# A change to a kernel

A Trainium2 kernel in raw Bass. Each change is traced through the code before it is run; then its result is given, and at the end why.

## The inputs

From the reference program:

~~~python
D_MODEL = 1024
BATCH = 1
SEQ = 256
DEPTH = 2
HEAD_DIM = 64
N_HEADS = D_MODEL // HEAD_DIM
N_KV_HEADS = 4
GROUP = N_HEADS // N_KV_HEADS
ROPE_THETA = 10000.0
RMS_EPS = 1e-6
NEG_INF = -1e30
POS_INF = 1e30
IDX_HEADS = 8
IDX_DIM = HEAD_DIM
DSA_TOPK = 256
DSA_Q_BLOCK = 128
CMP_LEN = 32
CMP_STRIDE = 16
CMP_HIDDEN = 256
SLC_LEN = 64
SLC_TOPN = 16
WINDOW = 512
NSA_Q_BLOCK = 64
N_NSA_BRANCH = 3
D_FF = 256 * ((8 * D_MODEL // 3 + 255) // 256)
N_EXPERTS = 8
TOP_K_EXPERTS = 2
D_FF_EXPERT = 7 * D_MODEL // 2
N_A_LAYERS = max(1, DEPTH // 2)
N_B_LAYERS = DEPTH - N_A_LAYERS
N_DENSE_LAYERS = (DEPTH + 1) // 2
N_MOE_LAYERS = DEPTH // 2
A_WIDTHS = (N_HEADS * HEAD_DIM, N_KV_HEADS * HEAD_DIM, N_KV_HEADS * HEAD_DIM, IDX_HEADS * IDX_DIM, IDX_DIM, IDX_HEADS)
A_IN = sum(A_WIDTHS)
B_IN = N_HEADS * HEAD_DIM + N_NSA_BRANCH * N_HEADS
KV_WIDTH = 2 * N_NSA_BRANCH * N_KV_HEADS * HEAD_DIM
F32 = jnp.float32
DEPTH_2 = 1
GRID_W = 64
CTX_LEN = 256
D_MIX = D_MODEL
def setup_inputs(seed=0):
    out = dict(first_inputs(seed))
    for name, value in second_inputs(seed + 1).items():
        if name != "x":
            out[name + "_2"] = value
    return out
def setup_inputs(seed=0):
    import zlib
    import numpy as np
    out = dict(_drawn_inputs(seed))
    spreads = {}
    factors = {'kv_gain': 3.488,
     'b_kv_ada': 8.0,
     'g_post_ffn_2': 4.748,
     'conv_b_2': 8.0,
     'mlstm_skip_2': 3.585,
     'b_router_group_2': 2.72,
     'b_router_expert_2': 8.0}
    for name, (base, spread) in spreads.items():
        noise = np.random.default_rng([zlib.crc32(name.encode()), seed]).standard_normal(out[name].shape)
        drawn = base * np.exp(spread * noise) if base else spread * noise
        out[name] = jnp.asarray(drawn.astype(out[name].dtype))
    for name, factor in factors.items():
        out[name] = (out[name] * factor).astype(out[name].dtype)
    return out
~~~

## The kernel

This version passes the check below. Parts that the changes do not touch are left out, as marked.

~~~python
import math
from contextlib import ExitStack
import numpy as np
import concourse.bass as bass
from concourse import mybir
F32 = mybir.dt.float32
I32 = mybir.dt.int32
ACT = mybir.ActivationFunctionType
ALU = mybir.AluOpType
AX = mybir.AxisListType.X
P = 128
D = 1024
KT = D // P
# ... lines 14 to 39 left out
PACK = [
# ... lines 41 to 43 left out
    ("before", P), ("iota", 96), ("part", 1),
    ("attn_gain", 2 * KT), ("ffn_gain", 2 * KT), ("kv_gain", KT), ("final_gain", KT),
    ("g_pre_mix", KT), ("g_post_mix", KT), ("g_pre_ffn", KT), ("g_post_ffn", KT),
    ("b_ada", 96), ("b_kv_ada", 16), ("b_ada_2", 48), ("c", KT), ("c2", KT * 2),
# ... lines 48 to 60 left out
def program(nc, A, out):
    with ExitStack() as ctx:
# ... lines 63 to 74 left out
        hT = sb("hT", [P, KT, T])
        uT = sb("uT", [P, KT, T])
# ... lines 77 to 88 left out
        psum = ctx.enter_context(nc.psum_tensor("psum", [P, 8, 512], F32))
        def pk(name, *dims):
            o, w = OFF[name]
            ap = pack[:, o:o + w]
            if dims:
                ap = ap.rearrange(f"p (a b) -> p a b", a=dims[0])
            return ap
        def ar(o, n):
            return arena[:, o:o + n]
# ... lines 98 to 140 left out
        act2 = uT.rearrange("p a n -> p (a n)").rearrange("p (a n) -> p a n", a=4)
# ... lines 142 to 161 left out
        class Mix:
            def __init__(self, tag, E, F, N, U, nslot, tab):
# ... lines 164 to 175 left out
                flat = uT.rearrange("p a n -> p (a n)")
# ... lines 177 to 184 left out
                return 2 if self.CH * self.U % 2 and c == 0 else 1
        mix = [Mix("m1", E1, F1, 96, 1, 7, posi[:, 0:64]), Mix("m2", E2, F2, 96, 1, 3, posi[:, 64:128])]
        by_token = sq.rearrange("p a n -> p (a n)").rearrange("p (t n) -> p t n", t=NT)
        res = sem("results")
        act_took = sem("act_took"); dve_took = sem("dve_took")
        vec = sem("vector_steps")
        consts = sem("consts_ready")
        s_cact = sem("c_activated")
        s_hT = sem("h_ready")
        s_ang = sem("angles_ready"); s_trig = sem("trig_ready")
        s_sq = sem("squares_ready"); s_norm = sem("normed"); s_part = sem("blocks_scaled")
        s_sqc = sem("context_squares"); s_normc = sem("context_normed")
        s_rope = sem("roped")
        s_relused = sem("relu_used")
        s_scored = sem("scored"); s_exp = sem("exponentials"); s_prob = sem("probs_normed")
        s_pv = sem("pv_done"); s_otook = sem("heads_taken")
        s_mod = sem("mods_ready")
        s_g = sem("gate_done"); s_u = sem("up_done"); s_sg = sem("silu_done")
        s_hid = sem("hidden_ready"); s_dn = sem("down_done"); s_y = sem("y_taken")
        s_xb = sem("windows_ready")
        s_top = sem("top_found"); s_e = sem("top_exponential"); s_lg = sem("gates_by_token")
        s_a = sem("choices_ready"); s_tab = sem("tables_ready")
        s_fin = sem("final_rows")
        s_ctxT = sem("context_ready"); s_pad = sem("pads_zero"); s_blk = sem("blocks_ready")
        s_conv = sem("convolved"); s_act2 = sem("conv_activated")
        s_soft = sem("log_sigmoid_in"); s_softd = sem("log_sigmoid_out"); s_rows = sem("gate_rows_in")
        s_decay = sem("context_decays"); s_lat = sem("latent_rows_ready"); s_kw = sem("keys_weighted")
        s_max = sem("row_maxima"); s_gcol = sem("gate_columns_in"); s_gcold = sem("gate_columns_out")
        s_pexp = sem("gate_exponentials"); s_sm = sem("gated_scores"); s_var = sem("variances")
        s_std = sem("deviations"); s_hn = sem("heads_normed"); s_m = sem("mlstm_ready"); s_p2 = sem("pack2_in")
        ones = onesk
        ident = pk("ident")
        stream, state = [], {"slot": 0}
        landed = [0] * NSLOT
        place, freed = {}, {}
        def add(name, src, a, b, rel=None, slot=None):
            if slot is None:
                slot = state["slot"]
                state["slot"] = (slot + 1) % NSLOT
            landed[slot] += 1
            place[name] = (slot, 16 * landed[slot], a, b)
            freed[name] = rel
            stream.append((name, src))
        def kcols(w, c0, c1):
# ... lines 229 to 239 stand in the diff
        for n in range(2):
            add_cols(f"wout.{n}", A["a_w_out"][0], 512 * n, 512 * n + 512)
        def add_ffn(tag, wg, wu, wd, F, half, behind):
            for c in range(-(-F // 512)):
                f0, f1 = 512 * c, min(512 * c + 512, F)
                end = half + -(-f1 // 256)
                add_cols(f"{tag}.g{c}", wg, f0, f1, rel=(s_g, end))
                add_cols(f"{tag}.u{c}", wu, f0, f1, rel=(s_u, end))
                for n, w, k in (behind[c] if c < len(behind) else ()):
                    add_cols(f"{n}.{k}", w, 512 * k, 512 * k + 512)
                add(f"{tag}.d{c}", wd[f0:f1, :].rearrange("(k p) n -> p k n", p=P), (f1 - f0) // P, D,
                    rel=(s_dn, end))
        add_ffn("ffn", A["ffn_w_gate"][0], A["ffn_w_up"][0], A["ffn_w_down"][0], D_FF, 0, batches)
        HALVES0 = D_FF // 256
        for n in range(3):
            add_cols(f"wkv.{n}", A["w_kv"], 512 * n, 512 * n + 512)
        for n, w in (("w1k", "cmp_w1_k"), ("w1v", "cmp_w1_v")):
            add(n, A[w].rearrange("(k p) n -> p k n", p=P), 16, 256)
        for n, (c0, c1) in enumerate(((0, 512), (512, 1024), (1024, 1072))):
            add_cols(f"wq.{n}", A["b_w_q"][0], c0, c1)
        for c in range(12):
            add_cols(f"ada2.{c}", A["w_ada_2"][0], 512 * c, 512 * c + 512)
        for n in range(2):
            add_cols(f"bout.{n}", A["b_w_out"][0], 512 * n, 512 * n + 512)
        BEFORE_MOE1 = len(stream)
        SLOT1 = state["slot"]
        for j in range(7):
            mix[0].slots.append((SLOT1 + j) % NSLOT if j < 6 else NSLOT)
        AFTER_MOE1 = len(stream)
        add("ctx2", A["ctx_2"][0].rearrange("(t p) n -> p t n", p=P), NT, D)
        for n in range(3):
            add_cols(f"win2.{n}", A["w_in_2"][0], 512 * n, 512 * n + 512)
        for n in range(2):
            add_cols(f"out2.{n}", A["w_out_2"][0], 512 * n, 512 * n + 512)
        mix[1].slots = [(state["slot"] + i) % NSLOT for i in range(3)]
        def slot_view(slot, a, b):
            v = ring[:, slot, :] if slot < NSLOT else slot7
            return v[:, 0:a * b].rearrange("p (a b) -> p a b", a=a)
        def tile_chunk(m, u, c, r):
            M = mix[m]
            if m == 0:
                n = 3 * c + r
                return M.slots[n % 7], n % 7, 3, n // 7 + 1
            return M.slots[3 * u + r], 3 * u + r, 1, 1
        for n, nm in enumerate([f"ada0.{c}" for c in range(12)] + [f"{n}.{c}" for n, _, c in ada_rest]):
            freed[nm] = (s_acc, n + 1)
        jobs = []
        taken = {"A": 0, "V": 0}
        took_sem = {"A": act_took, "V": dve_took}
        seen = {"A": 0, "V": 0}
        mark = {}
        def open_job(pe, label, who):
            n = len(jobs)
            if n >= len(RR):
                _, w, k = jobs[n - len(RR)]
                pe.wait_ge(took_sem[w], k)
            taken[who] += 1
            jobs.append((label, who, taken[who]))
            mark.setdefault(label, []).append((took_sem[who], taken[who]))
            return psum[:, RR[n % len(RR)], :], mark[label][-1]
        def next_job(eng, label, who):
            n = [i for i, j in enumerate(jobs) if j[1] == who][seen[who]]
            assert jobs[n][0] == label, (jobs[n], label)
            seen[who] += 1
            eng.wait_ge(res, n + 1)
            return psum[:, RR[n % len(RR)], :]
        def b3(ap, a):
            return ap.rearrange("p (a n) -> p a n", a=a)
        def bc(ap, a):
            return ap.rearrange("p (a n) -> p a n", a=1).to_broadcast([ap.shape[0], a, ap.shape[1]])
        ATT = {"dsa": 32, "nsa": 96}
        att_base = {"dsa": 0, "nsa": 32}
        def att_units(kind):
            if kind == "dsa":
                return [(h, t, 0, P * (t + 1)) for h in range(NH) for t in range(NT)]
            return [(h, t, b, NCMP if b == 0 else P * (t + 1)) for h in range(NH) for t in range(NT) for b in range(3)]
        cw = ar(3072, 1024).rearrange("p (i g n) -> p i g n", i=2, g=4)
        abv = ar(1024, 2048).rearrange("p (t c g n) -> p t c g n", t=2, c=2, g=4)
        M_SCALE = DH ** -0.5
        def srange(j, t):
            return (0, P * (t + 1)) if j < MH else (P * t, T)
        def mlstm_units():
            return [(j, t) for j in range(8) for t in range(NT)]
        def M(i):
            return mods[:, KT * i:KT * i + KT]
        def M2(i, which):
            return mods[:, 112:208].rearrange("p (a w) -> p a w", w=2)[:, KT * i:KT * i + KT, which]
# ... lines 327 to 333 stand in the diff
        @block.tensor
        def _(pe):
            def chunk(name):
                slot, val, a, b = place[name]
                pe.wait_ge(land[slot], val)
                return ring[:, slot, 0:a * b].rearrange("p (a b) -> p a b", a=a)
            def column_sums(n, acc, base):
                pe.wait_ge(s_acc, n)
                for j in range(4):
                    mm = pe.matmul(psum[:, 0, base + j:base + j + 1], acc[:, P * j:P * j + P], ones[:, 0:1],
                                   start=True, stop=True)
                mm.then_inc(s_sums, 1)
            def ada2_step(s):
                c, k = s // KT, s % KT
                if c < 12:
                    if k == 0:
                        ada2_step.w = chunk(f"ada2.{c}")
                        if c >= 2:
                            pe.wait_ge(s_rowc, c - 1)
                    r = HD * (c % 2)
                    mm = pe.matmul(psum[r:r + 2, 0, :], c2[:, k, :], ada2_step.w[:, k, :], start=(k == 0), stop=(k == KT - 1),
                                   skip_group_check=True)
                    if k == KT - 1:
                        mm.then_inc(s_row, 1)
                        freed[f"ada2.{c}"] = (s_row, c + 1)
                if s >= 10 and (s - 10) % KT == 0:
                    c = (s - 10) // KT
                    r = HD * (c % 2)
                    b, _ = open_job(pe, "acol", "V")
                    pe.wait_ge(s_rowc, c + 1)
                    for j in range(4):
                        mm = pe.transpose(b[:, 2 * j:2 * j + 2], tmp[r:r + 2, 0, P * j:P * j + P], ident[r:r + 2, r:r + 2])
                    mm.then_inc(res, 1)
            def norm():
                b, _ = open_job(pe, "ms", "A")
                norm.n += 1
                pe.wait_ge(s_sq, norm.n)
                for k in range(KT):
                    mm = pe.matmul(b[:, 0:T], ones[:], sq[:, k, :], start=(k == 0), stop=(k == KT - 1))
                mm.then_inc(res, 1)
            norm.n = 0
            def proj(label, who, wt, c0, nblk, X, rows=P, last=False, kt=KT):
                b, took = open_job(pe, label, who)
                for j in range(nblk):
                    for k in range(kt):
# ... lines 379 to 390 left out
            def frees(name):
                freed[name] = (res, len(jobs))
# ... lines 393 to 511 left out
            def routing(m, X):
# ... lines 513 to 522 left out
                pe.matmul(b[:, 0:E], pk("before"), a[:, 0, :], start=True, stop=True)
                pe.matmul(b[:, E:2 * E], pk("before"), a[:, 1, :], start=True, stop=False)
# ... lines 525 to 564 left out
                pe.wait_ge(*mark["byt"][-1])
                gather()
                last = pe.value_load(M.tab[0:1, TABLE:TABLE + 1], min_val=0, max_val=TABLE - 2)
                with pe.Fori(0, last + 1) as q:
                    for u in range(U):
                        for c in range(CH):
                            n = CH * u + c
                            w = chunk_of(q, u, c, 0)
                            if c == 0:
                                pe.wait_ge(M.xgA, q * U + (u + 1))
                                pe.wait_ge(M.xgV, q * U + (u + 1))
                            else:
                                pe.wait_ge(M.sg, q * (CH * U) + n)
                            for f in range(4):
                                for k in range(KT):
                                    mm = pe.matmul(psum[:, 0, N * f:N * f + N], w[:, k, P * f:P * f + P], M.xg[:, k, :],
                                                   start=(k == 0), stop=(k == KT - 1), skip_group_check=True)
                            mm.then_inc(M.g, 1)
                            w = chunk_of(q, u, c, 1)
                            if c > 0:
                                pe.wait_ge(M.hid, q * (CH * U) + (n + 2))
                            for f in range(4):
                                for k in range(KT):
                                    mm = pe.matmul(psum[:, 1, N * f:N * f + N], w[:, k, P * f:P * f + P], M.xg[:, k, :],
                                                   start=(k == 0), stop=(k == KT - 1), skip_group_check=True)
                            mm.then_inc(M.u, 1)
                            if c == 0:
                                pe.wait_ge(M.yA, q * U + (u + 1))
                                pe.wait_ge(M.yV, q * U + (u + 1))
                                pe.wait_ge(M.selg, q * U + (u + 1))
                                scatter()
                            else:
                                down(q, u, c - 1)
                            if c == CH - 1:
                                pe.wait_ge(M.sel, q * U + (u + 2))
                                pe.wait_ge(M.hid, q * (CH * U) + (n + 3))
                                gather()
                                down(q, u, c)
                done = last * U + (U + 1)
                pe.wait_ge(M.yA, done)
                pe.wait_ge(M.yV, done)
                pe.wait_ge(M.selg, done)
                scatter()
            pe.wait_ge(s_pack, 16)
            pe.wait_ge(consts, 1)
# ... lines 610 to 616 stand in the diff
            w = chunk("win.0")
            proj("raw", "A", w, 0, 2, uT)
            proj("raw", "A", w, 256, 2, uT)
            frees("win.0")
            rope_unit("pair", 0)
            w = chunk("win.1")
            proj("raw", "A", w, 0, 2, uT)
            rope_unit("pair", 1)
            proj("raw", "A", w, 256, 2, uT)
            frees("win.1")
            rope_unit("pair", 2)
            w = chunk("win.2")
            proj("raw", "A", w, 0, 2, uT)
            rope_unit("pair", 3)
            tokproj("v", "A", w, 256, 256, uT)
            frees("win.2")
            rope_unit("dup", 4)
            w = chunk("win.3")
            proj("raw", "A", w, 0, 2, uT)
            rope_unit("pair", 5)
            proj("raw", "A", w, 256, 2, uT)
            frees("win.3")
            rope_unit("pair", 6)
            w = chunk("win.4")
            proj("raw", "A", w, 0, 1, uT, rows=HD)
# ... lines 642 to 647 stand in the diff
                for h in range(IDX_H):
                    b, _ = open_job(pe, "I", "A")
                    r = (h % 2) * HD
                    pe.matmul(b[:, 0:L], iqT[r:r + HD, h // 2, P * t:P * t + P], ikd[r:r + HD, 0:L],
                              start=True, stop=True).then_inc(res, 1)
            pe.wait_ge(*mark["v"][0])
            attention("dsa", [lambda r, g, L: kd[r:r + HD, 0, g, 0:L]],
                      [lambda w, j, g: vt[0:w, 0, j, HD * g:HD * g + HD]])
            pe.wait_ge(s_otook, 8)
            for n in range(2):
# ... lines 658 to 669 stand in the diff
            norm()
            pe.wait_ge(s_norm, 3)
            w = chunk("wkv.0")
            proj("raw", "A", w, 0, 2, uk)
            proj("raw", "A", w, 256, 2, uk)
            frees("wkv.0")
            rope_unit("dup", 8)
            w = chunk("wkv.1")
            proj("raw", "A", w, 0, 2, uk)
            rope_unit("vdup", 9)
            tokproj("v", "A", w, 256, 256, uk)
            frees("wkv.1")
            rope_unit("dup", 10)
            w = chunk("wkv.2")
            proj("raw", "A", w, 0, 2, uk)
            tokproj("v", "A", w, 256, 256, uk)
            frees("wkv.2")
            rope_unit("dup", 11)
            for n, nm in enumerate(("w1k", "w1v")):
                w = chunk(nm)
                b, _ = open_job(pe, "w1", "A")
                pe.wait_ge(s_xb, n + 1)
                for cb in range(2):
                    for j in range(16):
                        mm = pe.matmul(b[:, 60 * cb:60 * cb + 60], w[:, j, P * cb:P * cb + P], xb[:, j, :, :],
                                       start=(j == 0), stop=(j == 15))
                mm.then_inc(res, 1)
                frees(nm)
            w2k, w2v = pk("w2k", 2), pk("w2v", 2)
            pe.wait_ge(*mark["w1"][1])
            b, _ = open_job(pe, "kc", "V")
            for cb in range(2):
                mm = pe.matmul(b[:, 0:60], w2k[:, cb, :], hid60[:, 0, cb, :], start=(cb == 0), stop=(cb == 1))
            mm.then_inc(res, 1)
            b, _ = open_job(pe, "vc", "V")
            for g in range(NKV):
                for cb in range(2):
                    mm = pe.matmul(b[0:NCMP, HD * g:HD * g + HD], hid60[:, 1, cb, NCMP * g:NCMP * g + NCMP],
                                   w2v[:, cb, :], start=(cb == 0), stop=(cb == 1))
            mm.then_inc(res, 1)
            w = chunk("wq.0")
            proj("raw", "A", w, 0, 2, uT)
            proj("raw", "A", w, 256, 2, uT)
            frees("wq.0")
            rope_unit("pair", 12)
            w = chunk("wq.1")
            proj("raw", "A", w, 0, 2, uT)
            rope_unit("pair", 13)
            proj("raw", "A", w, 256, 2, uT)
            frees("wq.1")
            rope_unit("pair", 14)
            w = chunk("wq.2")
            tokproj("gates", "A", w, 0, 48, uT)
            frees("wq.2")
# ... lines 724 to 733 left out
            for n in range(2):
# ... lines 735 to 737 left out
                frees(f"bout.{n}")
            norm()
            pe.wait_ge(s_norm, 4)
            router(uT, "router", E1)
            routing(0, uT)
# ... lines 743 to 753 left out
            frees("ctx2")
            norm()
# ... lines 756 to 760 left out
            norm()
# ... lines 762 to 764 left out
            for j in range(MH):
                b, _ = open_job(pe, "xm", "A")
                for sgm, X in enumerate((uT, ctxT)):
# ... lines 768 to 771 left out
            frees("win2.0")
            for n, label in ((1, "z"), (2, "uf")):
                w = chunk(f"win2.{n}")
                proj(label, "A", w, 0, 2, uT)
                proj(label, "A", w, 256, 2, uT)
                frees(f"win2.{n}")
# ... lines 778 to 895 left out
            for hp in range(2):
                b, _ = open_job(pe, "hT", "V")
# ... lines 898 to 903 left out
            for n in range(2):
                w = chunk(f"out2.{n}")
                for i in range(2):
                    b, _ = open_job(pe, "y", "A")
                    for jj in range(2):
                        for k in range(KT):
                            X = sq[:, k, :] if k < 4 else uf[:, k - 4, :]
# ... lines 911 to 913 left out
                frees(f"out2.{n}")
            norm()
            norm()
            pe.wait_ge(s_norm, 8)
            router(uT, "router2", 20)
            routing(1, uT)
# ... lines 920 to 923 left out
            norm()
            pe.wait_ge(s_hT, 8)
            for t in range(NT):
                for g in range(2):
                    b, _ = open_job(pe, "oT", "V")
                    for k in range(4):
                        mm = pe.transpose(b[:, P * k:P * k + P], hT[:, 4 * g + k, P * t:P * t + P], ident)
                    mm.then_inc(res, 1)
        @block.scalar
        def _(act):
# ... lines 934 to 936 left out
            def norm(X, ready):
                act.wait_ge(*ready)
                if norm.n:
                    act.wait_ge(s_norm, norm.n)
                norm.n += 1
                act.activation(sq[:], X[:], ACT.Square).then_inc(s_sq, 1)
                b = next_job(act, "ms", "A")
                act.activation(root[:], b[:, 0:T], ACT.Sqrt, bias=epsc[:, 0:1]).then_inc(act_took, 1)
            norm.n = 0
# ... lines 946 to 1030 left out
            norm(hT, (s_hT, 1))
            shift(uT, M(0), s_norm)
# ... lines 1033 to 1049 left out
            norm(hT, (s_hT, 2))
            shift(uT, M(3), s_norm)
            silu(0, HALVES0)
            norm(hT, (s_hT, 3))
            shift(uk, M(12))
            shift(uT, M(6), s_norm)
# ... lines 1056 to 1070 left out
            norm(hT, (s_hT, 4))
            shift(uT, M(9), s_norm)
# ... lines 1073 to 1078 left out
            norm(hT, (s_hT, 5))
# ... lines 1080 to 1083 left out
            norm(hT, (s_hT, 6))
            shift(ctxT, M2(0, 1), s_normc)
            shift(uT, M2(0, 0), s_norm)
# ... lines 1087 to 1146 left out
            norm(yT, mark["y"][3])
            norm(hT, (s_hT, 7))
            shift(uT, M2(3, 0), s_norm)
# ... lines 1150 to 1156 left out
            norm(yT, (s_y, 3))
        @block.vector
        def _(dve):
            count = {}
            def V(ins, s=None):
                s = s or vec
                count[s] = count.get(s, 0) + 1
                ins.then_inc(s, 1)
                dve.wait_ge(s, count[s])
            def N(ins, s):
                count[s] = count.get(s, 0) + 1
                ins.then_inc(s, 1)
            tt, ts, stt = dve.tensor_tensor, dve.tensor_scalar, dve.scalar_tensor_tensor
            def scaled(dst, X, g, r):
                for k in range(KT):
                    stt(dst[:, k, :], X[:, k, :], g[:, k:k + 1], r, ALU.mult, ALU.mult).then_inc(s_part, 1)
            def norm(n, X, outs):
                dve.wait_ge(*mark["ms"][n])
                V(dve.reciprocal(rstd[:], root[:]))
                for dst, g in outs:
                    scaled(dst, X, g, rstd[:])
                count[s_norm] = count.get(s_norm, 0) + 1
            def mods_from(n, chunks, src0, w, bias, rep):
                dve.wait_ge(s_sums, chunks)
                o = psum[:, 0, src0:src0 + w].rearrange("p (a b) -> p a b", b=rep)
                m = mods[:, src0:src0 + w].rearrange("p (a b) -> p a b", b=rep)
                V(stt(m, o, float(D), bias.rearrange("p (a b) -> p a b", b=1).to_broadcast([P, w // rep, rep]), ALU.mult, ALU.add), s_mod)
            def weigh(name, acc):
                slot, val, a, b = place[name]
                dve.wait_ge(land[slot], val)
                w = slot_view(slot, a, b)
                V(ts(acc, w[:, 0, :], cact[:, 0:1], None, ALU.mult))
                for k in range(1, KT):
                    V(stt(acc, w[:, k, :], cact[:, k:k + 1], acc, ALU.mult, ALU.add), s_acc if k == KT - 1 else None)
            def gain(dst, scale, g):
                V(stt(dst, scale, 1.0, g, ALU.add, ALU.mult))
            def G(i):
                return gsc[:, KT * i:KT * i + KT]
            def rope_pair(dst, src, src_ready, n=2):
                b = next_job(dve, "rot", "V")
                dve.wait_ge(*src_ready)
                V(tt(b3(tmp[:, 0], 2), b3(b, 2), bc(trig[:, 1, :], 2), ALU.mult), dve_took)
                V(tt(b3(tmp[:, 1], 2), src, bc(trig[:, 0, :], 2), ALU.mult))
                return tt(dst, b3(tmp[:, 0], 2), b3(tmp[:, 1], 2), ALU.add)
            def rope_dup(dst, names=("dup", "rotdup"), n=2):
                b = next_job(dve, names[0], "V")
                w = n * T
                V(tt(b3(tmp[:, 1, 0:w], n), b3(b[:, 0:w], n), bc(trig[:, 0, :], n), ALU.mult), dve_took)
# ... lines 1205 to 1212 stand in the diff
                          ALU.mult, ALU.add), dve_took)
                dve.sem_inc(s_hT, 1)
            def ada2_columns(c):
                b = next_job(dve, "acol", "V")
                m = mods[:, 112 + 8 * c:120 + 8 * c].rearrange("p (a b) -> p a b", b=2)
                bias = pk("b_ada_2")[:, 4 * c:4 * c + 4].rearrange("p (a b) -> p a b", b=1).to_broadcast([P, 4, 2])
                V(tt(m, b[:, 0:8].rearrange("p (a b) -> p a b", b=2), bias, ALU.add), dve_took)
            def attention(kind, masks, gate=None):
                units, base = att_units(kind), att_base[kind]
                for s in range(len(units) + 1):
                    if s < len(units):
                        h, t, br, L = units[s]
                        b = next_job(dve, "S", "V")
                        V(stt(score[:, s % 3, 0:L], b[:, 0:L], SCALE, masks[br][:, t, 0:L], ALU.mult, ALU.add), dve_took)
                        V(dve.tensor_reduce(nmx[:, s % 4:s % 4 + 1], score[:, s % 3, 0:L], AX, ALU.max, negate=True), s_scored)
                    if kind == "nsa" and s >= 10 and (s - 10) % KT == 0:
                        ada2_columns((s - 10) // KT)
                    if s >= 1:
                        u = s - 1
                        h, t, br, L = units[u]
                        dve.wait_ge(s_exp, base + u + 1)
                        r = rinv[:, u % 4:u % 4 + 1]
                        V(dve.reciprocal(r, rsum[:, u % 4:u % 4 + 1]))
                        if gate is not None:
                            V(tt(r, r, gate[:, t, 3 * h + br:3 * h + br + 1], ALU.mult))
                        p = prob[:, u % 3, 0:L]
                        if kind == "nsa" and br == 0:
                            V(stt(p, p, r, pk("cmp01", NT)[:, t, :], ALU.mult, ALU.mult), s_prob)
                        else:
                            V(ts(p, p, r, None, ALU.mult), s_prob)
            def ffn_static(half, n):
                for h in range(n):
                    dve.wait_ge(s_sg, half + h + 1)
                    dve.wait_ge(s_u, half + h + 1)
                    if half + h >= 2:
                        dve.wait_ge(s_dn, half + h - 1)
                    N(tt(hid[:, h % 2], sg[:, h % 2], b3(psum[:, 2 + h % 2, :], 2), ALU.mult), s_hid)
                    if h % 2 == 0 and h // 2 < len(batches):
                        for name, _, c in batches[h // 2]:
                            weigh(f"{name}.{c}", acc1(ffn_static.n))
                            ffn_static.n += 1
            ffn_static.n = 1
            def mixture(m):
                M = mix[m]
# ... lines 1257 to 1311 left out
            def add_sums(gate):
                for j in range(KT):
                    ins = stt(hT[:, j, :], psum[:, 4 + j // 2, T * (j % 2):T * (j % 2) + T], gate[:, j:j + 1], hT[:, j, :],
# ... lines 1315 to 1343 left out
                V(tt(p2, p1, small[:, 5:7, 0:1], ALU.mult))
                b = next_job(dve, "rank", "V")
                rkc = small[:, 7:10, 16:16 + E]
                V(ts(rkc, b[:, 0:3 * E].rearrange("p (a n) -> p a n", a=3), float(D), None, ALU.mult), dve_took)
                cnt, tiles, incl, base = rkc[:, 2, :], small[:, 4, 0:E], small[:, 4, 16:16 + E], small[:, 4, 32:32 + E]
                one = small[:, 6, 0:E]
                V(ts(tiles, cnt, float(N), 1.0, ALU.is_gt, ALU.add))
                for j in range(2, M.tiles_max):
                    V(stt(tiles, cnt, float(N * j), tiles, ALU.is_gt, ALU.add))
                V(dve.memset(one, 1.0))
                V(dve.tensor_tensor_scan(incl, one, tiles, 0.0, ALU.mult, ALU.add))
                V(tt(base, incl, tiles, ALU.subtract))
                V(ts(base, base, float(N), None, ALU.mult))
                V(tt(rkc[:, 0:2, :], rkc[:, 0:2, :], bc(base, NT), ALU.add))
                for i, oh in enumerate((oh1, oh2)):
                    V(tt(w, rkc[:, 0:2, :], oh, ALU.mult))
                    V(dve.tensor_reduce(cols3(54 + 2 * i), w, AX, ALU.add), s_lg if i else None)
                table, less, iota = small[:, 5, 16:48], small[:, 6, 16:48], pk("iota")[:, 0:TABLE]
                V(ts(table, iota, incl[:, 0:1], None, ALU.is_ge))
                for e in range(1, E):
                    V(stt(table, iota, incl[:, e:e + 1], table, ALU.is_ge, ALU.add))
                V(ts(table, table, float(E - 1), None, ALU.min))
                V(ts(less, iota, float(M.U), incl[:, E - 1:E], ALU.mult, ALU.is_lt))
                V(dve.tensor_reduce(cols[:, 59:60], less, AX, ALU.add))
                V(ts(cols[:, 59:60], cols[:, 59:60], -1.0, None, ALU.add))
                V(dve.tensor_copy(M.tab[:, 0:TABLE], table))
                V(dve.tensor_copy(M.tab[:, TABLE:TABLE + 1], cols[:, 59:60]), s_tab)
            def windows(n, src, pe_cols):
                v = src.rearrange("p g (m r) -> p r g m", r=16)
                for half in range(2):
                    for hb in range(2):
                        p0 = HD * half
                        dst = xb[p0:p0 + HD, 8 * hb:8 * hb + 8, :, :]
                        ins = []
                        for j in range(8):
                            ins = ts(dst[:, j], v[p0:p0 + HD, 2 * j + half, :, hb:hb + NCMP],
                                     pe_cols[p0:p0 + HD, 8 * hb + j:8 * hb + j + 1], None, ALU.add)
                V(ins, s_xb)
            V(dve.memset(onesk[:], 1.0 / D))
            V(dve.memset(zeros[:], 0.0))
            V(dve.memset(epsc[:], EPS), consts)
            dve.wait_ge(s_pack, 16)
            for t in range(NT):
                for g in range(2):
                    b = next_job(dve, "xT", "V")
# ... lines 1389 to 1399 stand in the diff
            V(ts(ang[:, 2, :], ang[:, 2, :], pk("inv"), None, ALU.mult))
            two_pi = 2 * math.pi
            C1 = 6.28125
            C2 = float(np.float32(np.float32((two_pi - C1) * 2 ** 20).astype(np.int32).astype(np.float64) / 2 ** 20))
            C3 = two_pi - C1 - C2
            for i, (turn, lift) in enumerate(((0.25, math.pi / 2), (0.0, 0.0))):
                a, k = ang[:, i, :], ang[:, 3, :]
                V(ts(k, ang[:, 2, :], 1 / two_pi, turn, ALU.mult, ALU.add))
                V(ts(k, k, 12582912.0, 12582912.0, ALU.add, ALU.subtract))
                V(stt(a, k, -C1, ang[:, 2, :], ALU.mult, ALU.add))
                V(stt(a, k, -C2, a, ALU.mult, ALU.add))
                V(stt(a, k, -C3, a, ALU.mult, ALU.add))
                V(ts(a, a, lift, 3.1415925, ALU.add, ALU.min))
                V(ts(a, a, -3.1415925, None, ALU.max))
            dve.sem_inc(s_ang, 1)
# ... lines 1415 to 1422 stand in the diff
            V(ts(iw[:], b[:, 0:16].rearrange("p (t n) -> p t n", t=2), IDX_H ** -0.5 * HD ** -0.5, None, ALU.mult), dve_took)
            V(rope_dup(b3(ikd, 1), ("dup0", "rotdup0"), 1), s_rope)
            causal = pk("causal", NT)
            for t in range(NT):
                L = P * (t + 1)
                for h in range(IDX_H):
                    i = IDX_H * t + h
                    dve.wait_ge(*mark["I"][i])
                    w = iw[:, t, h:h + 1]
                    if h == 0:
                        V(ts(acc8[:, 0:L], rel[:, i % 2, 0:L], w, None, ALU.mult), s_relused)
                    else:
                        V(stt(acc8[:, 0:L], rel[:, i % 2, 0:L], w, acc8[:, 0:L], ALU.mult, ALU.add), s_relused)
                V(tt(work[:, 0:L], acc8[:, 0:L], causal[:, t, 0:L], ALU.add))
                for _ in range(TOPK // 8):
                    V(dve.max(top8[:], work[:, 0:L]))
                    V(dve.match_replace(work[:, 0:L], top8[:], work[:, 0:L], TAKEN))
# ... lines 1440 to 1450 stand in the diff
            gain(G(2), M(13), pk("kv_gain"))
            gain(G(3), M(7), pk("attn_gain")[:, KT:2 * KT])
            gain(G(4), M(10), pk("ffn_gain")[:, KT:2 * KT])
            norm(2, hT, [(uk, G(2)), (uT, G(3))])
            V(rope_dup(kd[:, 0, 0:2, :]))
            V(rope_dup(kd[:, 0, 2:4, :]), s_rope)
            for i in range(2):
                b = next_job(dve, "dup", "V")
                V(dve.tensor_copy(vcd[:, 512 * i:512 * i + 512], b), dve_took)
            dve.sem_inc(s_rope, 1)
            count[s_rope] += 1
            V(rope_dup(kd[:, 1, 0:2, :]))
            V(rope_dup(kd[:, 1, 2:4, :]), s_rope)
            V(rope_dup(kd[:, 2, 0:2, :]))
            V(rope_dup(kd[:, 2, 2:4, :]), s_rope)
            windows(0, kd[:, 0], pk("pe_k"))
            dve.wait_ge(*mark["w1"][0])
            windows(1, vcd.rearrange("p (g n) -> p g n", g=4), pk("pe_v"))
            b = next_job(dve, "kc", "V")
            V(dve.tensor_copy(kcT, b3(b[:, 0:60], 4)), dve_took)
            b = next_job(dve, "vc", "V")
            V(dve.tensor_copy(vc[0:NCMP], b3(b[0:NCMP, 0:256], 4)), dve_took)
            for i in range(4):
                V(rope_pair(qT[:, 2 * i:2 * i + 2, :], raw[:, i % 2], mark["raw"][12 + i]), s_rope)
            dve.wait_ge(*mark["gates"][0])
            attention("nsa", [pk("cmpneg", NT), causal, causal], gates)
            ada2_columns(11)
            residual(M(8))
            norm(3, hT, [(uT, G(4))])
            gain(G(5), M2(1, 0), pk("g_pre_mix"))
            gain(G(6), M2(1, 1), pk("g_pre_mix"))
            V(tt(G(7), M2(2, 0), pk("g_post_mix"), ALU.mult))
            gain(G(8), M2(4, 0), pk("g_pre_ffn"))
            V(tt(G(9), M2(5, 0), pk("g_post_ffn"), ALU.mult))
            b = next_job(dve, "router", "V")
            lg = small[:, 0:2, 32:32 + E1]
            V(dve.tensor_copy(lg, b[:, 0:2 * E1].rearrange("p (t n) -> p t n", t=2)), dve_took)
            top2(0, lg)
            mixture(0)
            add_sums(M(11))
            for t in range(NT):
                for g in range(2):
                    b = next_job(dve, "xT", "V")
                    V(dve.tensor_copy(ctxT[:, 4 * g:4 * g + 4, P * t:P * t + P], b3(b, 4)), dve_took)
# ... lines 1495 to 1497 left out
            for k in range(KT):
                ins = stt(uT[:, k, :], hT[:, k, :], pk("final_gain")[:, k:k + 1], rstd[:], ALU.mult, ALU.mult)
# ... lines 1500 to 1502 left out
            V(tt(hT[:], uT[:], sincos[:], ALU.add), s_hT)
            dve.wait_ge(*mark["msc"][0])
            V(dve.reciprocal(rstd_c, root_c))
            scaled(ctxT, ctxT, G(6), rstd_c)
            norm(5, hT, [(uT, G(5))])
# ... lines 1508 to 1622 left out
            for hp in range(2):
                b = next_job(dve, "hT", "V")
# ... lines 1625 to 1631 left out
            def norm_residual(n, X, g):
# ... lines 1633 to 1635 left out
                for k in range(KT):
                    ins = stt(hT[:, k, :], xn[:, k, :], g[:, k:k + 1], hT[:, k, :], ALU.mult, ALU.add)
                V(ins, s_norm)
                dve.sem_inc(s_hT, 1)
            norm_residual(6, yT, G(7))
            norm(7, hT, [(uT, G(8))])
# ... lines 1642 to 1661 left out
            norm_residual(8, yT, G(9))
# ... lines 1663 to 1732 left out
def constants():
# ... lines 1734 to 1757 left out
    C["before"] = (np.arange(P)[:, None] < np.arange(P)[None, :]) / D
# ... lines 1759 to 1776 left out
BIG = ["w_ada", "w_kv_ada", "w_ada_2", "a_w_in", "a_w_out", "ffn_w_gate", "ffn_w_up", "ffn_w_down", "w_kv",
       "cmp_w1_k", "cmp_w1_v", "b_w_q", "b_w_out", "moe_w_gate", "moe_w_up", "moe_w_down", "w_in_2", "w_out_2",
       "w_gate_2", "w_up_2", "w_down_2", "x", "positions", "ctx_2"]
def kernel(**inputs):
# ... lines 1781 to 1788 left out
    for n in ("attn_gain", "ffn_gain", "kv_gain", "final_gain", "b_ada", "b_kv_ada", "b_ada_2"):
# ... lines 1790 to 1820 left out
    A = {n: nc.dram_tensor(f"in_{n}", a.shape, mybir.dt.from_np(a.dtype), kind="ExternalInput").ap()
         for n, a in arrays.items()}
# ... lines 1823 to 1826 left out
~~~

## The check

Each version is built for the chip and then run in the instruction-level simulator with its race detector on. The run must end, and the outputs must be finite and agree with the reference within bounds. A version can fail by a data race, a semaphore race, a deadlock, NaN or inf, wrong values, a read of memory that it has not written, or a refusal by the build. The simulator fills memory that was never written with NaN and refuses most reads of bytes that still belong to an earlier tile.

## Change 1, to the kernel above

~~~diff
--- before.py
+++ after.py
@@ -229,11 +229,14 @@
             return w.rearrange("(k p) n -> p k n", p=P)[:, :, c0:c1]
         def add_cols(name, w, c0, c1, **kw):
             add(name, kcols(w, c0, c1), w.shape[0] // P, c1 - c0, **kw)
-        for c in range(12):
+        FIRST = 4
+        for c in range(FIRST):
             add_cols(f"ada0.{c}", A["w_ada"][0], 512 * c, 512 * c + 512)
         w_in = A["a_w_in"][0]
         for n, (c0, c1) in enumerate(((0, 512), (512, 1024), (1024, 1536), (1536, 2048), (2048, 2120))):
             add_cols(f"win.{n}", w_in, c0, c1)
+        for c in range(FIRST, 12):
+            add_cols(f"ada0.{c}", A["w_ada"][0], 512 * c, 512 * c + 512)
         ada_rest = [("ada1", A["w_ada"][1], c) for c in range(12)] + [("kvada", A["w_kv_ada"], c) for c in range(4)]
         batches = [ada_rest[i:i + 3] for i in range(1, 16, 3)]
         add_cols("ada1.0", A["w_ada"][1], 0, 512)
@@ -327,7 +330,7 @@
         ctx_sq = ar(6160, 2048).rearrange("p (k n) -> p k n", k=KT)
         root_c, rstd_c = trig[:, 0, :], trig[:, 1, :]
         def acc0(c):
-            return ar(4096 + 512 * c, 512)
+            return ar(4096 + 512 * c if c < FIRST else 8192 + 512 * (c - FIRST) if c < 7 else 10240 + 512 * (c - 7), 512)
         def acc1(n):
             return ar(512 * n, 512)
         block = ctx.enter_context(nc.Block())
@@ -610,7 +613,7 @@
             transposes_in(uk_rows, s_x, 16)
             pe.wait_ge(s_cact, 1)
             c2 = cact[:, KT:3 * KT].rearrange("p (k a) -> p k a", a=2)
-            for c in range(12):
+            for c in range(FIRST):
                 column_sums(c + 1, acc0(c), 4 * c)
             norm()
             pe.wait_ge(s_norm, 1)
@@ -642,6 +645,8 @@
             tokproj("iw", "V", w, 64, 8, uT)
             frees("win.4")
             rope_unit("one", 7)
+            for c in range(FIRST, 7):
+                column_sums(c + 1, acc0(c), 4 * c)
             pe.wait_ge(s_rope, 8)
             for t in range(NT):
                 L = P * (t + 1)
@@ -658,12 +663,18 @@
                 w = chunk(f"wout.{n}")
                 for i in range(2):
                     proj("mix", "V", w, 256 * i, 2, oT)
-                frees(f"wout.{n}")
+                    if i == 1:
+                        frees(f"wout.{n}")
+                    if 2 * n + i:
+                        c = 6 + 2 * n + i
+                        column_sums(c + 1, acc0(c), 4 * c)
             norm()
             settle()
             pe.wait_ge(s_norm, 2)
             ffn(static_names("ffn", 6), 0, HALVES0, uT)
             pe.wait_ge(s_sg, HALVES0)
+            for c in (10, 11):
+                column_sums(c + 1, acc0(c), 4 * c)
             for n in range(16):
                 column_sums(13 + n, acc1(n), 48 + 4 * n)
             pe.wait_ge(s_y, 1)
@@ -1205,8 +1216,10 @@
                 b = next_job(dve, names[1], "V")
                 V(tt(b3(tmp[:, 0, 0:w], n), b3(b[:, 0:w], n), bc(trig[:, 1, :], n), ALU.mult), dve_took)
                 return tt(dst, b3(tmp[:, 0, 0:w], n), b3(tmp[:, 1, 0:w], n), ALU.add)
-            def residual(gate):
+            def residual(gate, before=None):
                 for i in range(4):
+                    if before:
+                        before(i)
                     b = next_job(dve, "mix", "V")
                     V(stt(hT[:, 2 * i, :], b[:, 0:T], gate[:, 2 * i:2 * i + 1], hT[:, 2 * i, :], ALU.mult, ALU.add))
                     V(stt(hT[:, 2 * i + 1, :], b[:, T:2 * T], gate[:, 2 * i + 1:2 * i + 2], hT[:, 2 * i + 1, :],
@@ -1389,11 +1402,10 @@
                     V(dve.tensor_copy(hT[:, 4 * g:4 * g + 4, P * t:P * t + P], b3(b, 4)), dve_took)
             dve.sem_inc(s_hT, 1)
             dve.wait_ge(s_cact, 1)
-            for c in range(12):
+            for c in range(FIRST):
                 weigh(f"ada0.{c}", acc0(c))
-            mods_from(0, 12, 0, 48, pk("b_ada")[:, 0:48], 1)
+            mods_from(0, FIRST, 0, 16, pk("b_ada")[:, 0:16], 1)
             gain(G(0), M(1), pk("attn_gain")[:, 0:KT])
-            gain(G(1), M(4), pk("ffn_gain")[:, 0:KT])
             norm(0, hT, [(uT, G(0))])
             dve.wait_ge(s_pos, 16)
             V(dve.tensor_copy(ang[:, 2, :], posi[:]))
@@ -1415,8 +1427,11 @@
             dve.wait_ge(s_trig, 1)
             for i in range(4):
                 V(rope_pair(qT[:, 2 * i:2 * i + 2, :], raw[:, i % 2], mark["raw"][i]), s_rope)
+                if i % 2:
+                    weigh(f"ada0.{4 + i // 2}", acc0(4 + i // 2))
             V(rope_dup(kd[:, 0, 0:2, :]))
             V(rope_dup(kd[:, 0, 2:4, :]), s_rope)
+            weigh("ada0.6", acc0(6))
             V(rope_pair(iqT[:, 0:2, :], raw[:, 1], mark["raw"][5]), s_rope)
             V(rope_pair(iqT[:, 2:4, :], raw[:, 0], mark["raw"][6]), s_rope)
             b = next_job(dve, "iw", "V")
@@ -1440,11 +1455,16 @@
                 V(ts(work[:, 0:L], work[:, 0:L], TAKEN, NEG, ALU.is_gt, ALU.mult))
                 V(tt(selm[:, t, 0:L], work[:, 0:L], causal[:, t, 0:L], ALU.add))
             attention("dsa", [selm])
+            mods_from(0, 6, 16, 8, pk("b_ada")[:, 16:24], 1)
+            residual(M(2), lambda i: weigh(f"ada0.{7 + i}", acc0(7 + i)))
+            mods_from(0, 10, 24, 16, pk("b_ada")[:, 24:40], 1)
+            gain(G(1), M(4), pk("ffn_gain")[:, 0:KT])
+            norm(1, hT, [(uT, G(1))])
+            weigh("ada0.11", acc0(11))
             weigh("ada1.0", acc1(0))
-            residual(M(2))
-            norm(1, hT, [(uT, G(1))])
             ffn_static(0, HALVES0)
             dve.wait_ge(s_dn, HALVES0)
+            mods_from(1, 12, 40, 8, pk("b_ada")[:, 40:48], 1)
             add_sums(M(5))
             mods_from(1, 28, 48, 48, pk("b_ada")[:, 48:96], 1)
             mods_from(2, 28, 96, 16, pk("b_kv_ada"), 1)
~~~

### Trace

1. The hunks, in order.
- H1: the weight stream becomes ada0.0-3, win.0-4, ada0.4-11, ada1.0; ring slots and `landed` counts shift.
- H2: `acc0(c)` sits at arena 4096+512c for c<4, 8192+512(c-4) for c=4..6, 10240+512(c-7) for c=7..11.
- H3: PE runs `column_sums` for c=0..3 only at the start (s_acc, s_sums, PSUM bank 0).
- H4: PE runs `column_sums` for c=4,5,6 after `rope_unit("one", 7)`.
- H5: PE runs `column_sums` for c=7,8,9 after mix jobs 1,2,3; `frees` moves inside the i loop.
- H6: PE runs `column_sums` for c=10,11 after the FFN.
- H7: `residual` gains a `before(i)` hook.
- H8: DVE weighs 0..3, forms mods 0:16, drops `gain(G(1))`.
- H9: DVE weighs 4,5,6 among the rope steps.
- H10: DVE forms mods 16:24, 24:40, 40:48, weighs 7..10 in `residual`, weighs 11 and ada1.0 after `norm(1)`.

2. Do the s_acc numbers still match? DVE weighs in the order ada0.0..3, 4 (i=1), 5 (i=3), 6, 7..10, 11, ada1.0, then the batches. That is the order of `freed[nm] = (s_acc, n + 1)`, so ada0.c frees at c+1 and ada1.0 at 13. PE sums c=0..11 in ascending order, so s_sums reaches c+1 after ada0.c and 28 after the sixteen `acc1` sums. Both counts agree with `mods_from(1, 28, ...)`.

3. Does each `mods_from` wait for its columns? Chunk c writes bank 0 columns 4c..4c+3.
- Columns 0:16 need c=0..3: wait 4.
- Columns 16:24 need c=4,5: wait 6.
- Columns 24:40 need c=6..9: wait 10.
- Columns 40:48 need c=10,11: wait 12.
M(0), M(1) lie in 0:16, M(2) in 16:24, M(3), M(4) in 24:40, M(5) in 40:48; each is formed before its DVE reader. ACT's `shift(uT, M(3), s_norm)` has its body left out; the `scaled` outputs of `norm(1)` follow the third `mods_from` in DVE order. s_mod gains three increments; `V(...)` waits for each, and any other waiter would stand in left-out lines.

4. Can the ring deadlock? NSLOT is left out; `mix[0].slots` puts an extra slot at index NSLOT after six ring slots, which points to 6. With 6, stream index i uses slot i%6 and needs index i-6 freed. Indices: ada0.0-3 = 0..3, win = 4..8, ada0.4-11 = 9..16, ada1.0 = 17, wout = 18,19, ffn.g0 = 20, u0 = 21.
- ada0.4 (9) needs ada0.3, ada0.5 needs win.0, ada0.6 needs win.1: all freed before DVE asks.
- ada0.7-9 need win.2-4; ada0.10 needs s_acc 5, ada0.11 needs 6, ada1.0 needs 7.
- wout.0 (18) needs ada0.7, s_acc 8. `before(0)` weighs ada0.7 ahead of `next_job(dve, "mix", "V")`, so it arrives. wout.1 needs s_acc 9, from `before(1)`, which needs only mix job 0 from wout.0.
- g0 needs s_acc 10, u0 needs 11, index 22 needs 12, index 23 (third from the batch, or later) needs 13; all come before `ffn_static`.
No cycle forms in the ring.

5. Can PE and DVE block each other? After `rope_unit("one", 7)` PE waits for s_acc 5, 6, 7; DVE gives these after rope jobs PE issued earlier. In the wout loop PE issues mix1, waits 8; mix2, waits 9; mix3, waits 10. DVE gives 8 before mix0, 9 before mix1, 10 before mix2. DVE's wait for s_sums 10 follows, and PE reaches it without needing DVE further. After the FFN PE waits for s_sg and s_acc 11, 12, both given before DVE's wait on s_sums 12. The waits all resolve.

6. Bank 0 at the second `mods_from`. It waits for 6 while c=6 also writes bank 0. PE finishes c=4,5,6 in program order before the "I" matmuls and attention; DVE's attention waits on `res` for those later matmuls, and the Trainium skill, TensorE: Matmul & The Clock Gate, states that matmuls complete in program order. So c=6 is done. The next writer, c=7, waits for s_acc 8, which `weigh` gives after `V(...)` has waited for the read's completion on s_mod. Closed. The first `mods_from` is closed the same way by s_acc 5.

7. Bank 0 at the third `mods_from`. The wait for 10 covers c=9. The next bank-0 writer, the FFN or c=10, follows `pe.wait_ge(s_norm, 2)`, behind DVE's `norm(1)`. Columns 24:28 from c=6 must survive attention and mix; RR is left out, so whether a job uses bank 0 is not printed. Later `start=True` sums clear bits, not data, and each column is a single-matmul group.

8. Bank 0 at the fourth `mods_from`. DVE runs `mods_from(1, 12, 40, 8, ...)`: `dve.wait_ge(s_sums, 12)`, then reads `psum[:, 0, 40:48]` on all 128 partitions. On PE, c=11 raises s_sums to 12 and the next line is `column_sums(13 + n, acc1(n), 48 + 4 * n)`. Its only wait is `pe.wait_ge(s_acc, 13 + n)`.
- n=0 waits for 13, given by `weigh("ada1.0")` before the FFN.
- n=1..15 wait for 14..28, given in `ffn_static`: HALVES0 = 2816/256 = 11, five batches at h=0,2,4,6,8, three weighs each.
All of these precede DVE's wait on s_sums 12 in DVE order, so none carries knowledge of the read. PE writes columns 48..111 of bank 0, 64 matmuls, while DVE is free to read columns 40:48. H6 prints the lines between the two loops, and no wait stands there; `pe.wait_ge(s_y, 1)` comes after. In the other direction DVE waits for 12, not 28. The columns are disjoint, but the Trainium skill, PSUM — Partial Sum Buffer, states that two engines on one bank and quadrant collide even at different addresses. Nothing orders this pair: a bank conflict.

9. Arena placement. acc0(4..6) covers 8192..9728, acc0(7..11) covers 10240..12800. acc0(10) and acc0(11) must live through the FFN, and acc0(4..6) through the rope phase. The arena size and the other views (lines 98 to 140) are left out, so overlap cannot be checked. Each acc is written by `weigh` before the s_acc wait that admits its reader.

10. Smaller points. `frees(f"wout.{n}")` at i==1 records the same `len(jobs)` as before, since `column_sums` opens no job. G(1) is written before `norm(1)` reads it. The moved weighs use the same SBUF operands on DVE; `cact` is read later than before, and its writer is left out.

11. Weighing. Counts, ring and waits close in steps 2 to 7. Step 8 finds a DVE read of bank 0 unordered against PE's writes to the same bank, on every schedule, and it stands entirely in printed lines. An arena overlap (step 9) or an s_mod miscount (step 3) could come earlier but is only possible. The forecast is a data race by PSUM bank conflict at `mods_from(1, 12, 40, 8, ...)`.

Verdict before the run: it fails with a data race (chance of passing: 22 in 100).

### Result

The version failed with a data race.

~~~text
PsumBankConflict: PSUM bank conflict (core 0): DVE READ(psum) and the earlier PE WRITE(psum) both use PSUM bank 0, partitions 0-31, and nothing orders them: the earlier instruction is PE instruction #994 and engine DVE is only synchronized with PE instructions through #984.
Prior Instruction I-1313 :  PE Matmult out=[dt.float32@psum_set+57:[[4096, 128], [1, 1]]] in=[dt.float32@onesk_set:[[128, 128], [1, 1]], dt.float32@arena_set+1152:[[13632, 128], [1, 128]]] start_tensor_calc=True stop_tensor_calc=True tile_size=(128, 128) tile_position=(0, 0) 
Current Instruction I-6965 : DVE TensorScalarPtr wait:S[columns_summed]>=12 out=[dt.float32@mods_set+40:[[208, 128], [1, 8]]] in=[dt.float32@psum_set+40:[[4096, 128], [1, 8]], 1024, dt.float32@pack_set+1703:[[2773, 128], [1, 8]]] op0=AluOpType.mult reverse0=False op1=AluOpType.add reverse1=False apply_transpose=False is_tensor_scalar_addr=False is_scalar_tensor_tensor=True is_tensor_tensor_scan=False negate_second_output=False  update:S[mods_ready]++1
~~~

## Trying a fix

Step 8 found it. The current instruction is the DVE read of `psum_set+40` waiting for `columns_summed` 12; PE #994 writes column 57 from `arena_set+1152`, the n=2, j=1 sum, beyond #984. A repair must hold the read until all 28 sums have finished.

~~~diff
--- before.py
+++ after.py
@@ -1465,5 +1465,5 @@
             ffn_static(0, HALVES0)
             dve.wait_ge(s_dn, HALVES0)
-            mods_from(1, 12, 40, 8, pk("b_ada")[:, 40:48], 1)
+            mods_from(1, 28, 40, 8, pk("b_ada")[:, 40:48], 1)
             add_sums(M(5))
             mods_from(1, 28, 48, 48, pk("b_ada")[:, 48:96], 1)
~~~

At `s_sums` 28 PE has finished every bank 0 sum and next waits for `s_y`, which DVE should give only after this read. No cycle arises: the sums need `s_acc` up to 28, all given by the end of `ffn_static`. Columns 40:48 keep their data, since later sums write other columns. The remaining risk is a fault the first one hid, in the left-out arena views or in an `s_mod` waiter among the left-out lines; both seem unlikely. Chance of passing: 86 in 100.

The patched version passed the check.

The pass confirms that the reported pair is ordered in the simulator; it was not run on a chip. The patch cures the fault, and gives up the overlap of the DVE read and `add_sums(M(5))` with the last sixteen sums. A PE wait on `s_mod` before those sums would also serve, so it was too strict to say that a repair must hold the read until all 28 sums have finished. That DVE gives `s_y` only after this read rests on left-out lines, as the forecast's "should" admits.

## Why change 1 failed

The rule comes from the Trainium skill, PSUM — Partial Sum Buffer: two engines on one bank and quadrant need an order, even at disjoint columns.

The sixteen-sum loop also stood in the passing kernel. There columns 0:48 were read at the start, before `weigh("ada1.0", ...)`, so s_acc 13 carried the order.

A chip would be harmed where the accesses overlap in time: that page reports a collision error, status 1004, and mostly wrong data for the reader.

The trace in hindsight. Step 8 decided it, with the right read, writer loop and rule. One false detail, step 4: "index 23 (third from the batch, or later)"; the batch holds indices 22, 23, 24, so 23 is its second entry. Another, step 10: the moved weighs do not use the same SBUF operands, since `acc0` gives chunks 4 to 11 other arena addresses and the new stream order shifts their ring slots. Neither touches the verdict.

Step 4 rested on a guessed NSLOT of 6; step 7 on the unprinted RR; steps 3 and 9 left the s_mod waiters and arena views open. The failing run reached the fourth `mods_from` without a report, which supports steps 4 to 6. The message gives an arena row of 13632, above acc0's end at 12800. The patched version keeps `acc0`, all six s_mod increments and the second `mods_from` with its wait of 6, and it passed, so those doubts close for the simulator. The trace named no second fault.

To carry over. When one late PSUM read is split into several partial reads, check for each what PE writes next into the same bank and quadrant. Either PE must wait there for an increment that comes after that read completes, or the read must wait until those writes are done. Disjoint columns of one bank and quadrant give no protection.
